# A change to a kernel

A Trainium2 kernel in Tile. Each change is traced through the code before it is run; then its result is given, and at the end why.

## The inputs

From the reference program:

~~~python
D_MODEL = 1024
BATCH = 1
SEQ = 128
DEPTH = 1
DEC_BATCH = 1
DEC_SEQ = 512
PAST_LEN = 128
GRID_W = 64
D_A = 512
NH_A = 4
DH_A = D_A // NH_A
CHUNK = 128
D_B = 512
CONV_W = 31
D_FF = 2816
FFN_CONV = 3
N_MOD = 6
SPLIT_SIZES = (D_A, D_A, D_A, D_A, NH_A, NH_A, NH_A, NH_A, 2 * D_B, D_MODEL, D_MODEL)
IN_COLS = 4 * D_A + 4 * NH_A + 2 * D_B + 2 * D_MODEL
FORGET_BIAS = 3.0
EPS = 1e-6
kernel_name = "hybrid_mlstm_conformer_dit_step"
_first_inputs = setup_inputs
_narrow_inputs = setup_inputs
~~~

The reference program's inputs, by name, type and shape:

~~~text
x_prompt: float32 [1, 128, 1024]
x_sample: float32 [1, 512, 1024]
c: float32 [1, 1024]
state_C: float32 [1, 1, 2, 4, 128, 128]
state_n: float32 [1, 1, 2, 4, 128]
state_m: float32 [1, 1, 2, 4]
c_ctx: float32 [1024]
w_ada: float32 [1, 1024, 6144]
b_ada: float32 [1, 6144]
norm1_g: float32 [1, 1024]
w_in: float32 [1, 1024, 5136]
b_in: float32 [1, 5136]
mlstm_norm_g: float32 [1, 512]
w_proj_a: float32 [1, 512, 1024]
conv_dw_w: float32 [1, 31, 512]
conv_dw_b: float32 [1, 512]
conv_ln_g: float32 [1, 512]
conv_ln_b: float32 [1, 512]
w_proj_b: float32 [1, 512, 1024]
w_out: float32 [1, 1024, 1024]
norm2_g: float32 [1, 1024]
w_up: float32 [1, 1024, 5632]
ffn_dw_w: float32 [1, 3, 3, 2816]
ffn_dw_b: float32 [1, 2816]
w_down: float32 [1, 2816, 1024]
final_norm_g: float32 [1024]
~~~

## The kernel

This version passes the check below. Parts that the changes do not touch are left out, as marked.

~~~python
from contextlib import ExitStack
import numpy as np
import concourse.bass as bass
import concourse.tile as tile
from concourse import mybir
from concourse._compat import with_exitstack
F32 = mybir.dt.float32
F32R = mybir.dt.float32r
BF16 = mybir.dt.bfloat16
AF = mybir.ActivationFunctionType
ALU = mybir.AluOpType
P = 128
D = 1024
KD = D // P
NCTX = 128
NLAT = 512
T = NCTX + NLAT
TH = T // 2
NH = 4
NCH = T // P
CONV_W = 31
PADW = 15
TF = 656
D_FF = 2816
NF = D_FF // P
NFH = NF // 2
GRID_W = 64
ROWP = GRID_W + 1
NROW = NLAT // GRID_W
GF = NCTX + 1 + NROW * ROWP
EPS = 1e-6
QS = float(P) ** -0.5
BIG = 1e30
_COLS = {}
_n = 0
for _name, _w in [("c", 16), ("b_ada", 48), ("norm1_g", 8), ("b_q", 4), ("b_k", 4), ("b_o", 4), ("b_gi", 1),
                  ("b_gf", 1), ("b_ua", 4), ("b_ub", 4), ("b_ga", 8), ("b_gb", 8), ("mlstm_g", 4),
                  ("conv_b", 4), ("ln_g", 4), ("ln_b", 4), ("conv_w", 4 * CONV_W), ("norm2_g", 8),
                  ("ffn_b", NF), ("ffn_w", NF * 9), ("final_g", 8), ("m0", 1)]:
    _COLS[_name] = (_n, _n + _w)
    _n += _w
NCOLS = _n
NSEL = 128 + 128 + 4 + 8 + 8
NMASK = 2 * 128
UPS = [list(range(0, NFH + 1)), list(range(NFH + 1, NF))]
DNS = [list(range(0, NFH)), list(range(NFH, NF))]
NA = 38
NA2 = 21
NACT2 = 10
NAD = 4
HOLE = 600.0
NB = 15
NC2 = 11
SLACK = 450.0
ROOM = 400.0
COLD = 0.0
TL = 384
SLACK_FFN = -1000.0
MARGIN = 0.0
NFST = 256
NAD1 = 6
NST = 3
NWT = 3
FIRST = [("u", 0), ("u", 4), ("g", 0), ("k", 0)]
ORDER = [("u", 0), ("g", 0), ("k", 0), ("q", 0), ("k", 1), ("q", 1), ("u", 1), ("v", 0), ("u", 2), ("u", 3),
         ("k", 2), ("q", 2), ("k", 3), ("q", 3), ("v", 1), ("o", 0), ("o", 1), ("o", 2), ("o", 3)]
BRANCH = [(w[0], int(w[1])) for w in
          "g0 g1 a0 a1 g2 a2 g3 a3 b0 b1 g4 a4 b2 g5 a5 b3 g6 a6 b4 g7 a7 b5 b6 b7".split()]
def _blocks():
    b = []
    held = {0: 2, 1: 3}
    for k in range(KD):
        b += [(nm, k, m) for nm, m in FIRST]
    for nm, m in ORDER:
        if nm == "v":
            held[len(b) // GB] = len(b) // GB + NWT
            held[len(b) // GB + 1] = 0
            b += [("v", k, 2 * m + i) for k in range(KD) for i in range(2)]
        else:
            for mm in (m, m + 4) if nm == "u" else (m,):
                if (nm, mm) not in FIRST:
                    b += [(nm, k, mm) for k in range(KD)]
    for nm, m in BRANCH:
        if nm == "g":
            b += [(n, k, m) for n in ("ga", "gb") for k in range(KD)]
        else:
            b += [("p" + nm, k, m) for k in range(4)]
    b += [("woA", k, m) for m in range(2) for k in range(KD - 1)] + [("woA", KD - 1, m) for m in range(2)]
    b += [("woA", k, m) for m in range(2, 8) for k in range(KD)]
    b += [("woB", k, m) for m in range(8) for k in range(KD)]
    for nm in ("upA", "upB"):
        b += [(nm, k, m) for k in range(KD) for m in (0, NF)] + [(nm, k, 1) for k in range(KD)]
    b += [("up", k, NF + 1) for k in range(KD)]
    for i, (fs, ks) in enumerate(zip(UPS, DNS)):
        for f in fs[2:] if i == 0 else fs:
            b += [("up", k, f) for k in range(KD)]
            b += [("up", k, NF + f) for k in range(KD)]
        for nm, npre in (("dn", 0),) if i == 0 else (("dnA", 3), ("dnB", 0)):
            b += [(nm, f, m) for m in range(npre) for f in ks[:-1]]
            b += [(nm, ks[-1], m) for m in range(npre)]
            b += [(nm, f, m) for m in range(npre, 8) for f in ks]
    return b, held
GB = 8
BLOCKS, HELD = _blocks()
NSTART = 2
NGRP = -(-len(BLOCKS) // GB)
class _Timed:
    def __init__(self, eng, order, key):
        self._eng, self._order, self._key = eng, order, key
    def __getattr__(self, name):
        fn = getattr(self._eng, name)
        def call(*args, **kw):
            ops = [a for a in (*args, *kw.values()) if hasattr(a, "tensor")]
            if self._key == "V":
                self._order.before(ops)
            self._order.issue(self._key, name, ops, args, kw)
            return fn(*args, **kw)
        return call
class _Order:
    LAT = 150.0
    SETS = {AF.Sqrt: 0, AF.Exp: 1, AF.Tanh: 1, AF.Ln: 2, AF.Gelu_apprx_tanh: 3}
    def __init__(self):
        self.free = {"Q": 1700.0}
        self.ready = {}
        self.side = []
        self.bg = {}
        self.line = None
        self.filling = False
        self.table = None
        self.hold = False
        self.slack = SLACK
        self.used = {}
        self.rings = {}
        self.avail = {}
    @property
    def now(self):
        return self.free.get("PE", 0.0)
    @staticmethod
    def _size(ap):
        n = 1
        for d in ap.shape[1:]:
            n *= d
        return n
# ... lines 144 to 168 left out
    def issue(self, key, name, ops, args, kw):
        out, ins = ops[0], ops[1:]
        acc = kw.get("accum_out")
# ... lines 172 to 184 left out
        if self.line is not None and key in ("V", "S", "G"):
            self.line[0] = max(self.line[0], done)
    def ring(self, key, tile_, bufs):
        names = self.rings.setdefault(key, [])
        names.append(tile_.tensor.name)
        if len(names) > bufs:
            self.avail[names[-1]] = self.used.get(names[-1 - bufs], 0.0)
        return tile_
    def force(self, t):
        while not t[2]:
            self._go(t)
    def before(self, ops):
        while self.idle_work() and not self.filling:
            t = max(self.ready.get(a.tensor.name, 0.0) for a in ops[1:] or ops)
            if t < self.free.get("V", 0.0) + HOLE:
                break
            self.fill()
    def spawn(self, gen):
        t = [0.0, gen, False]
        self.side.append(t)
        self._go(t)
        return t
    def _go(self, t):
        outer, self.line = self.line, t
        t[0] = self.now
        try:
            wait = next(t[1])
            t[0] = max(t[0] if wait is None else wait, self.now + 50.0)
        except StopIteration:
            t[2] = True
            self.side.remove(t)
        self.line = outer
    def until(self, *tiles):
        while True:
            t = max(self.ready.get(a.tensor.name, 0.0) for a in tiles) + MARGIN
            if t <= self.now:
                return
            yield t
    def room(self, key):
        while self.free.get(key, 0.0) > self.now + ROOM:
            yield self.free[key] - ROOM
    def step(self):
        for t in list(self.side):
            if not t[2] and t[0] <= self.now:
                self._go(t)
        while self.idle_work() and self.free.get("V", 0.0) < self.now + (SLACK if min(self.bg) < 20 else self.slack):
            self.fill()
    def finish_one(self):
        first = min((s for s in self.side if s is not self.line), key=lambda s: s[0])
        self.free["PE"] = max(self.now, first[0])
        self._go(first)
        self.step()
    def finish(self, *tasks):
        for t in tasks:
            while not t[2]:
                self.finish_one()
    def idle_work(self):
        return any(lane < 20 or not self.hold for lane in self.bg)
    def later(self, tag, fn, lane=0):
        self.bg.setdefault(lane, []).append((tag, fn))
    def fill(self):
        outer, self.line = self.line, None
        self.filling = True
        lane = min(self.bg, key=lambda k: k // 10)
        work = self.bg.pop(lane)
        work.pop(0)[1]()
        if work:
            self.bg[lane] = work
        self.line = outer
        self.filling = False
    def waits(self, tag):
        return any(t == tag for work in self.bg.values() for t, _ in work)
    def need(self, tag):
        while self.waits(tag):
            self.fill()
@with_exitstack
# ... lines 261 to 276 left out
):
    nc = tc.nc
    od = _Order()
    V, S, G, PE, Q = (_Timed(e, od, k) for e, k in ((nc.vector, "V"), (nc.scalar, "S"), (nc.gpsimd, "G"),
                                                    (nc.tensor, "PE"), (nc.sync, "Q")))
    cp = ctx.enter_context(tc.tile_pool(name="cp", bufs=1))
    ap = ctx.enter_context(tc.tile_pool(name="ap", bufs=NA))
    sp = ctx.enter_context(tc.tile_pool(name="sp", bufs=NST))
    wp = ctx.enter_context(tc.tile_pool(name="wp", bufs=NWT))
    sm = ctx.enter_context(tc.tile_pool(name="sm", bufs=2))
    pools = {}
    def psum_pools(nmm, nps):
        if pools:
            pools["stack"].close()
        pools["stack"] = st = ExitStack()
        pools["nmm"], pools["nps"] = nmm, nps
        od.rings.clear()
        pools["mm"] = st.enter_context(tc.tile_pool(name=f"mm{nmm}", bufs=nmm, space=bass.MemoryType.PSUM))
        pools["ps"] = st.enter_context(tc.tile_pool(name=f"ps{nps}", bufs=nps, space=bass.MemoryType.PSUM))
    psum_pools(2, 4)
    ctx.enter_context(tc.manual_schedule())
    first = ExitStack()
    adp = first.enter_context(tc.tile_pool(name="adp", bufs=2 * NAD1))
    def A(shape, dt=F32, name="a"):
        return ap.tile(shape, dt, tag="A", name=name)
    def small(shape, name):
        if shape[1] >= 64:
            return A(shape, name=name)
        return sm.tile(shape, F32, tag=name, name=name)
    def mm_ps():
        return od.ring("mm", pools["mm"].tile([P, 2, 512], F32, tag="mm", name="mm"), pools["nmm"])
    def ps():
        return od.ring("ps", pools["ps"].tile([P, 512], F32, tag="ps", name="ps"), pools["nps"])
    def halves(t):
        return t[:, 0:T].rearrange("p (h n) -> p h n", h=2)
    HALF = [slice(0, TH), slice(TH, T)]
    cols = cp.tile([P, NCOLS], F32, name="cols")
    sel = cp.tile([P, NSEL], F32, name="sel")
    ident = sel[:, 0:128]
    adasel = sel[:, 128:256]
    sel8 = sel[:, 260:268]
    def col(name, i=0):
        a = _COLS[name][0] + i
        return cols[:, a:a + 1]
    def colr(name):
        a, b = _COLS[name]
        return cols[:, a:b]
    bidx = {b: i for i, b in enumerate(BLOCKS)}
    stage = {}
    ready = {}
    lines = {}
    def load(g):
        if g in stage or g in ready or g >= NGRP:
            return
        t = od.ring("st", sp.tile([P, GB * P], F32, tag="st", name="wst"), NST)
        Q.dma_start(t, w_d[g])
        stage[g] = t
    def prep(g):
        if g in ready or g >= NGRP:
            return
        load(g)
        src = stage.pop(g)
        hi = od.ring("wh", wp.tile([P, GB * P], F32R, tag="wh", name="wh"), NWT)
        lo = od.ring("wl", wp.tile([P, GB * P], F32R, tag="wl", name="wl"), NWT)
        def parts():
            yield from od.until(src)
            S.activation(hi, src, AF.Copy)
            yield
            V.tensor_sub(lo, src, hi.bitcast(F32))
        ready[g] = (hi, lo)
        lines[g] = od.spawn(parts())
    state = {"g": -1}
    def W(b, width=P):
        g, o = divmod(bidx[b], GB)
        if g > state["g"]:
            state["g"] = g
            held = HELD.get(g)
            for gg in range(g, g + NWT if held is None else held):
                prep(gg)
            if g >= NSTART:
                for gg in range(g + NWT, g + NWT + NST - 1):
                    load(gg)
        if g in lines:
            od.force(lines.pop(g))
        hi, lo = ready[g]
        return hi[:, o * P:o * P + width], lo[:, o * P:o * P + width]
    def three(out, whl, xhl, first, last, shared=0):
        (wh, wl), (xh, xl) = whl, xhl
        for i, (o, s) in enumerate(out):
            PE.matmul(o, lhsT=wh, rhs=xh[:, s], start=first and (i, shared) != (0, 2), stop=False)
        od.step()
        for o, s in out:
            PE.matmul(o, lhsT=wh, rhs=xl[:, s], start=False, stop=False)
        od.step()
        for i, (o, s) in enumerate(out):
            PE.matmul(o, lhsT=wl, rhs=xh[:, s], start=False, stop=last and (i, shared) != (0, 1))
        od.step()
    def mtile(mat, m, ks, xs, pt=None, first=True, last=True):
        pt = mm_ps() if pt is None else pt
        outs = [(pt[:, h, 0:TH], HALF[h]) for h in range(2)]
        for i, k in enumerate(ks):
            three(outs, W((mat, k, m)), xs[i], first and i == 0, last and i == len(ks) - 1)
        return pt
    def views(pt, t, rows=slice(0, P)):
        if isinstance(pt, list):
            return [(a[rows], t[:, s]) for a, s in pt]
        return [(pt[rows, :, 0:TH], halves(t))]
    def split(src, name, hi=None, lo=None):
        hi = A([P, T], F32R, name + "h") if hi is None else hi
        lo = A([P, T], F32R, name + "l") if lo is None else lo
        S.activation(hi, src, AF.Copy)
        V.tensor_sub(lo, src, hi.bitcast(F32))
        return hi, lo
    ones32 = cp.tile([P, 32], F32, name="ones32")
    V.memset(ones32, 1.0)
    epsc = cp.tile([P, 1], F32, name="epsc")
    V.memset(epsc, EPS)
    bgrp = T // 4
    def colsum_into(pc, tile_, n, first, last):
        for g in range(4):
            PE.matmul(pc[32 * g:32 * g + 32, 0:n], lhsT=ones32, rhs=tile_[:, g * n:(g + 1) * n],
                      start=first, stop=last, tile_position=(0, 32 * g))
    def bcast(r, n):
        out = []
        for h in range(2):
            pt = ps()
            for j in range(2):
                g = 2 * h + j
                PE.matmul(pt[:, j * n:(j + 1) * n], lhsT=sel[:, 256 + g:257 + g].to_broadcast([P, P]), rhs=r,
                          start=True, stop=True)
            out.append(pt[:, 0:2 * n])
        return out
    def rstd(src, w, scale, name):
        y = small([P, w], name + "y")
        S.activation(y, src, AF.Sqrt, scale=scale, bias=epsc)
        v = small([P, w], name + "v")
        V.tensor_scalar(v, src, scale, EPS, op0=ALU.mult, op1=ALU.add)
        V.reciprocal(y, y)
        t = small([P, w], name + "t")
        V.tensor_mul(t, y, y)
        V.scalar_tensor_tensor(t, t, -0.5, v, op0=ALU.mult, op1=ALU.mult)
        V.scalar_tensor_tensor(y, t, 1.5, y, op0=ALU.add, op1=ALU.mult)
        return y
    def sqrt_table():
        t = small([P, 1], "warm")
        S.activation(t, epsc, AF.Sqrt)
# ... lines 423 to 431 left out
    def ada1_load(j):
        t = [adp.tile([P, 4, 256], F32, tag="ad1", name="adst") for _ in range(2)]
        for i in range(2):
            Q.dma_start(t[i], ada1_d[j, :, 4 * i:4 * i + 4, :])
        adst[j] = t
# ... lines 437 to 453 left out
    sc_pad = cp.tile([P, KD, 32], F32, name="sc_pad")
    V.memset(sc_pad, 0.0)
    V.tensor_scalar(sc_pad[:, :, 0:2], th.rearrange("p (k c) -> p k c", c=2), 0.5, None, op0=ALU.mult)
    mods = cp.tile([P, 48, 2], F32, name="mods")
    sc1p = cp.tile([P, 8], F32, name="sc1p")
    V.tensor_scalar(sc1p, colr("b_ada")[:, 8:16], 1.0, None, op0=ALU.add)
    halfc = cp.tile([P, 40], F32, name="halfc")
    HC = {}
    o = 0
    for nm in ("b_ua", "b_ub", "b_o", "mlstm_g", "ln_g", "ln_b", "b_ga", "b_gb"):
# ... lines 464 to 468 left out
    def hcol(name, i):
        return halfc[:, HC[name] + i:HC[name] + i + 1]
    a1 = cp.tile([P, 8, 2], F32, name="a1")
# ... lines 472 to 532 left out
        for i, (nm, m) in enumerate(FIRST):
# ... lines 534 to 536 left out
    def tile_of(nm, m):
        return pu[FIRST.index((nm, m))] if (nm, m) in FIRST else mtile(nm, m, range(KD), hs)
    def glu(m):
        pa = tile_of("u", m)
        y = A([P, T], name="gy")
        for src, dst in views(pa, y):
            S.activation(dst, src, AF.Identity, scale=0.5, bias=hcol("b_ua", m))
        pb = tile_of("u", m + 4)
        t = A([P, T], name="gt")
        for src, dst in views(pb, t):
# ... lines 547 to 551 left out
    def glu_out(m, t, y, g):
        yield from od.until(t)
        V.scalar_tensor_tensor(g[:, 0:NCTX], t[:, 0:NCTX], 1.0, y[:, 0:NCTX], op0=ALU.add, op1=ALU.mult)
        V.scalar_tensor_tensor(g[:, NCTX + PADW:T + PADW], t[:, NCTX:T], 1.0, y[:, NCTX:T],
                               op0=ALU.add, op1=ALU.mult)
        add_conv(m, g)
    z = [None] * 4
    MID = CONV_W // 2
    def conv_tap(m, g, j):
        d = j - MID
        w = col("conv_w", m * CONV_W + j)
        if d == 0:
            z[m] = A([P, TF], name="z")
            V.tensor_scalar(z[m], g, w, col("conv_b", m), op0=ALU.mult, op1=ALU.add)
        else:
            a, b = max(0, -d), TF - max(0, d)
            V.scalar_tensor_tensor(z[m][:, a:b], g[:, a + d:b + d], w, z[m][:, a:b],
                                   op0=ALU.mult, op1=ALU.add)
    def add_conv(m, g):
        for j in [MID] + [j for j in range(CONV_W) if j != MID]:
            od.later("conv", lambda m=m, g=g, j=j: conv_tap(m, g, j), 10 + m % 2)
        conv_in.append(m)
    conv_in = []
    modp = cp.tile([P, 32, 2, 2], F32, name="modp")
    cb = []
    def ada_cond():
        for c in range(2):
            for i in range(2):
                t = A2([P, 512], name="cb")
                Q.dma_start(t, crow_d[c:c + 1, 512 * i:512 * i + 512].to_broadcast([P, 512]))
                e = A2([P, 512], name="cbt")
                S.activation(e, t, AF.Tanh, scale=0.5)
                cb.append(t)
                od.later("cond", lambda t=t, e=e: V.scalar_tensor_tensor(t, e, 1.0, t, op0=ALU.add, op1=ALU.mult), 20)
    adq = {}
    def ada_load(n):
        if n < 64:
            t, i = divmod(n, 2)
            st = adp2.tile([P, 512], F32, tag="ad", name="ad")
            Q.dma_start(st, ada2_d[t, :, 512 * i:512 * i + 512])
            adq[n] = st
    def ada_tile(n, c):
        t, i = divmod(n, 2)
        if n not in adq:
            ada_load(n)
        st = adq[n]
        junk = sm.tile([P, 512], BF16, tag="junk", name="junk", bufs=2)
        V.scalar_tensor_tensor(junk, st, 0.5, cb[2 * c + i], op0=ALU.mult, op1=ALU.mult,
                               accum_out=modp[:, t, i, c:c + 1])
        if c == 1:
            adq.pop(n)
            ada_load(n + NAD)
    def ada_done(a, b):
        V.tensor_add(mods[:, 16 + a:16 + b, :], modp[:, a:b, 0, :], modp[:, a:b, 1, :])
        V.tensor_add(mods[:, 16 + a:16 + b, :], mods[:, 16 + a:16 + b, :],
                     colr("b_ada")[:, 16 + a:16 + b].unsqueeze(2).to_broadcast([P, b - a, 2]))
    mid = ExitStack()
    mc = mid.enter_context(tc.tile_pool(name="mc", bufs=1))
    bp = mid.enter_context(tc.tile_pool(name="bp", bufs=NB))
    cp2 = mid.enter_context(tc.tile_pool(name="cp2", bufs=NC2))
    vp = mid.enter_context(tc.tile_pool(name="vp", bufs=2 * NCH))
    P1 = P + 1
    def B(shape, name):
        return bp.tile(shape, F32, tag="B", name=name)
    def C2(shape, name):
        return cp2.tile(shape, F32, tag="C", name=name)
    kT = {}
    qT = {}
    bqs = cp.tile([P, 4], F32, name="bqs")
    V.tensor_scalar(bqs, colr("b_q"), QS, None, op0=ALU.mult)
    def kq_tile(nm, m):
        pt = tile_of(nm, m)
        t = A([P, T], name=nm)
        for src, dst in views(pt, t):
            if nm == "k":
                S.activation(dst, src, AF.Identity, bias=col("b_k", m))
            else:
                S.activation(dst, src, AF.Identity, scale=QS, bias=bqs[:, m:m + 1])
        (kT if nm == "k" else qT)[m] = t
# ... lines 631 to 633 left out
    for p in range(2):
        for c in range(NCH):
            t = vp.tile([P, 2, P1], F32, tag="v", name="va")
# ... lines 637 to 639 left out
    def v_tile(p):
        for c in range(NCH):
            o = mm_ps()[:, 0, 0:256]
            tok = slice(c * P, (c + 1) * P)
            for k in range(KD):
                three([(o, slice(0, 256))], (hs[k][0][:, tok], hs[k][1][:, tok]), W(("v", k, 2 * p), 256),
                      k == 0, k == KD - 1)
            V.tensor_tensor(va[p, c][:, :, 0:P], o.rearrange("p (a b) -> p a b", a=2),
                            vb[:, 256 * p:256 * p + 256].rearrange("p (a b) -> p a b", a=2), op=ALU.add)
        vdone.append(p)
    GR = 64
    FW, BW = slice(0, 4), slice(32, 36)
    ca = mc.tile([P, NCH, P], F32, name="ca")
    ej = mc.tile([P, NCH, GR], F32, name="ej")
    decb = mc.tile([P, 8, NCH], F32, name="decb")
    ones64 = mc.tile([GR, P], F32, name="ones64")
    V.memset(ones64, 1.0)
    MR = A([P, T], F32R, name="MR")
    IR = A([P, T], F32R, name="IR")
    def gates(pg):
        gi = A([GR, T], name="gi")
        for src, dst in views(pg, gi, slice(0, GR)):
            S.activation(dst, src, AF.Identity, bias=col("b_gi")[0:GR])
        az = A([GR, T], name="az")
        for src, dst in views(pg, az, slice(GR, P)):
            S.activation(dst, src, AF.Abs, bias=col("b_gf")[GR:P])
        lf = A([GR, T], name="lf")
        for src, dst in views(pg, lf, slice(GR, P)):
            V.tensor_scalar(dst, src, col("b_gf")[GR:P], 0.0, op0=ALU.add, op1=ALU.min)
        S.activation(az, az, AF.Exp, scale=-1.0)
        S.activation(az, az, AF.Ln, bias=1.0)
# ... lines 671 to 679 left out
        M = A([GR, T], name="M")
# ... lines 681 to 730 left out
        for src, dst in ((M, MR), (inter, IR)):
# ... lines 732 to 745 left out
        pt = ps()
        PE.matmul(pt[:, 0:8 * NCH], lhsT=ones64, rhs=dg.rearrange("p a b -> p (a b)"), start=True, stop=True)
        V.tensor_copy(decb.rearrange("p a b -> p (a b)"), pt[:, 0:8 * NCH])
    Ca = mc.tile([P, 8, P + 1], F32, name="Ca")
# ... lines 750 to 752 left out
    maskb = mc.tile([P, 2, 4, P], BF16, name="maskb")
    for d in range(2):
        V.tensor_copy(maskb[:, d], mk0[:, d * P:(d + 1) * P].unsqueeze(1).to_broadcast([P, 4, P]))
    identb = mc.tile([P, P], BF16, name="identb")
    V.tensor_copy(identb, ident)
    selM = mc.tile([P, 8], F32R, name="selM")
# ... lines 759 to 762 left out
    PR = {}
# ... lines 764 to 807 left out
    def scan(p, d):
# ... lines 809 to 811 left out
        row = 32 * d
        def pre(c, last):
            V.tensor_mul(E[c][:, d], kq[c][:, 1], E[c][:, d])
            if last:
                return None
            kw = C2([P, 2, P], "kw")
            for i, h in enumerate(hd):
                V.tensor_scalar(kw[:, i, :], kq[c][:, 0, i, :], ca[:, c, GR + row + h:GR + row + h + 1], None,
                                op0=ALU.mult)
            return kw
        kw = pre(order[0], False)
        for n, c in enumerate(order):
# ... lines 824 to 845 left out
            rd = sm.tile([P, 2], F32, tag="rd", name="rd", bufs=4)
# ... lines 847 to 864 left out
    def square(p, c):
        yield from od.until(hf_[p, c])
        sq = C2([P, 2, P], "hsq")
        for i in range(2):
            S.activation(sq[:, i, :], hf_[p, c][:, i, :], AF.Square, accum_out=sa_[p][:, c, i:i + 1])
# ... lines 870 to 872 left out
        while not all(t[2] for t in t_sq[p]):
# ... lines 874 to 876 left out
        while any(h not in sgo for h in hd):
# ... lines 878 to 917 left out
    def conv_norm():
        while len(conv_in) < 4 or od.waits("conv"):
            yield
        yield from od.until(*z)
# ... lines 922 to 948 left out
        while not all(t[2] for t in ts_):
# ... lines 950 to 964 left out
        hi, lo = zs[m] = A([P, T], F32R, "zh"), A([P, T], F32R, "zl")
# ... lines 966 to 970 left out
    def gate_tile(nm, m):
        pt = mtile(nm, m, range(KD), hs)
        t = A2([P, T], name=nm) if m in (2, 3) else A([P, T], name=nm)
        S.activation(halves(t), pt[:, :, 0:TH], AF.Tanh, scale=0.5, bias=hcol("b_" + nm, m))
        sgt[nm, m] = t
    def o_tile(m):
        pt = mtile("o", m, range(KD), hs)
        t = A([P, T], name="sgo")
        S.activation(halves(t), pt[:, :, 0:TH], AF.Tanh, scale=0.5, bias=hcol("b_o", m))
        V.tensor_scalar(t, t, 1.0, hcol("mlstm_g", m), op0=ALU.add, op1=ALU.mult)
        sgo[m] = t
    t_gates = t_ml = None
    for nm, m in ORDER:
# ... lines 984 to 997 left out
    def A2(shape, dt=F32, name="b"):
        return ap2.tile(shape, dt, tag="B", name=name)
    def close_mid():
# ... lines 1001 to 1004 left out
        ap2 = ctx.enter_context(tc.tile_pool(name="ap2", bufs=NA2))
        adp2 = ctx.enter_context(tc.tile_pool(name="adp2", bufs=NAD))
# ... lines 1007 to 1009 left out
        for n in range(64):
# ... lines 1011 to 1013 left out
            for n1, a, b in ((15, 0, 8), (47, 8, 24), (63, 24, 32)):
                if n == n1:
                    od.later(tag, lambda a=a, b=b: ada_done(a, b), 20)
    def project(m, nm, src):
        pt = mtile(nm, m, range(4), src)
        t = sgt["ga" if nm == "pa" else "gb", m]
        V.scalar_tensor_tensor(halves(t), halves(t), 1.0, pt[:, :, 0:TH], op0=ALU.add, op1=ALU.mult)
    for nm, m in BRANCH:
# ... lines 1022 to 1036 left out
    def pieces(s):
        return [(c, max(a, s.start), min(b, s.stop)) for c, a, b in ((0, 0, NCTX), (1, NCTX, T))
                if max(a, s.start) < min(b, s.stop)]
    def mhalf(mat, m, ks, xs, s, pt=None, first=True, last=True):
        pt = mm_ps()[:, 0, 0:s.stop - s.start] if pt is None else pt
        for i, k in enumerate(ks):
            three([(pt, s)], W((mat, k, m)), xs[i], first and i == 0, last and i == len(ks) - 1)
        return pt
    def residual(xj, pt, gate, s):
        for c, a, b in pieces(s):
            V.scalar_tensor_tensor(xj[:, a:b], pt[:, a - s.start:b - s.start], gate[:, c:c + 1], xj[:, a:b],
                                   op0=ALU.mult, op1=ALU.add)
    x2 = []
    for m in range(8):
        t = A([P, T], name="x2")
        Q.dma_start(t, xT[m])
        x2.append(t)
    def square_sum(m, s, sums, name):
        sq = A([P, s.stop - s.start], name=name)
        S.activation(sq, x2[m][:, s], AF.Square)
        if m in (0, KD - 1):
            sums.append(sq)
            return
        yield from od.until(sq)
        V.tensor_add(sums[0], sums[0], sq)
    def sums_in(sums, adds, n):
        while not all(t[2] for t in adds):
            yield
        pc = ps()
        for i in range(2):
            yield from od.until(sums[i])
            colsum_into(pc, sums[i], n, i == 0, i == 1)
        return pc[:, 0:n]
    def bcast_part(r):
        pt = ps()
        n = r.shape[1]
        for g in range(4):
            PE.matmul(pt[:, g * n:(g + 1) * n], lhsT=sel[:, 256 + g:257 + g].to_broadcast([P, P]), rhs=r,
                      start=True, stop=True)
        return pt[:, 0:4 * n]
    a2 = cp.tile([P, 8, 2], F32, name="a2")
    h2 = []
    def norm2(h, sums, adds):
        pc = yield from sums_in(sums, adds, TH // 4)
        if h == 0:
# ... lines 1082 to 1095 left out
        while not all(t[2] for t in ts_):
            yield
        od.hold = h == 0
# ... lines 1099 to 1113 left out
    g1h = cp.tile([P, 8, 2], F32, name="g1h")
    V.tensor_scalar(g1h, mods[:, 16:24, :], 0.5, None, op0=ALU.mult)
    t_n2 = []
    for h in range(2):
        sums, adds = [], []
        mat, s = ("woA", "woB")[h], HALF[h]
        pts = [mhalf(mat, m, range(KD - 1), mg, s, last=False) for m in range(2 if h == 0 else 0)]
        for m in range(8):
            if m < len(pts):
                pt = mhalf(mat, m, [KD - 1], mg[KD - 1:], s, pt=pts[m], first=False)
            else:
                pt = mhalf(mat, m, range(KD), mg, s)
            residual(x2[m], pt, g1h[:, m, :], s)
            adds.append(od.spawn(square_sum(m, s, sums, "sq2")))
        t_n2.append(od.spawn(norm2(h, sums, adds)))
    gb_ = []
    for i in range(2):
        t = A([P, TF], name=f"gbuf{i}")
        G.memset(t, 0.0)
        gb_.append(t)
    g2c = mods[:, 40:48, :]
    def lat_rows(t):
        return t[:, NCTX + 1:GF].rearrange("p (r w) -> p r w", w=ROWP)
    acts = {}
    def ffn_tap(f, g, acc, i):
        L0 = NCTX + 1
        dh, dw = TAPS[i]
        if dh == 0 and dw == 0:
            V.tensor_scalar(acc[:, 0:GF], g[:, 0:GF], col("ffn_w", 9 * f + 4), col("ffn_b", f),
                            op0=ALU.mult, op1=ALU.add)
            return
        off = dh * ROWP + dw
        if dh == 0:
            a, b = max(0, -dw), GF - max(0, dw)
        else:
            a, b = max(L0, L0 - dh * ROWP), min(GF, GF - dh * ROWP)
            b = min(b, GF - off)
        V.scalar_tensor_tensor(acc[:, a:b], g[:, a + off:b + off], col("ffn_w", 9 * f + 4 + 3 * dh + dw),
                               acc[:, a:b], op0=ALU.mult, op1=ALU.add)
    TAPS = [(0, 0)] + [(dh, dw) for dh in (0, -1, 1) for dw in (-1, 0, 1) if dh or dw]
    accs = {}
    t_act = {}
    def ffn_gate(f, pgt):
        od.need(("ffn", f - 2))
        g = gb_[f % 2]
        S.activation(g[:, 0:NCTX], pgt[:, 0, 0:NCTX], AF.Copy)
        S.activation(lat_rows(g)[:, 0:3, 0:GRID_W], pgt[:, 0, NCTX:TH].rearrange("p (r w) -> p r w", w=GRID_W), AF.Copy)
        S.activation(lat_rows(g)[:, 3:8, 0:GRID_W], pgt[:, 1, 0:TH].rearrange("p (r w) -> p r w", w=GRID_W), AF.Copy)
        accs[f] = acc = A([P, TF], name="acc")
        for i in range(9):
            od.later(("ffn", f), lambda i=i: ffn_tap(f, g, acc, i), f % 2)
    def ffn_out(f, pvt):
        while od.waits(("ffn", f)):
            yield
        acc = accs.pop(f)
        yield from od.until(acc)
        ge = A([P, T], name="ge")
        S.activation(ge[:, 0:NCTX], acc[:, 0:NCTX], AF.Gelu_apprx_tanh)
        S.activation(ge[:, NCTX:T].rearrange("p (r w) -> p r w", w=GRID_W), lat_rows(acc)[:, :, 0:GRID_W],
                     AF.Gelu_apprx_tanh)
        yield
        V.tensor_mul(halves(ge), halves(ge), pvt[:, :, 0:TH])
        if f in range(0, NACT2) or f in range(NFH + 1, NFH + 1 + NACT2):
            hi, lo = A2([P, T], F32R, "ah"), A2([P, T], F32R, "al")
        else:
            hi, lo = A([P, T], F32R, "acth"), A([P, T], F32R, "actl")
        yield
        S.activation(hi, ge, AF.Copy)
        yield
        V.tensor_sub(lo, ge, hi.bitcast(F32))
        acts[f] = (hi, lo)
    def ffn_act(f, pvt):
        t_act[f] = od.spawn(ffn_out(f, pvt))
    def ffn_tile(f):
        ffn_gate(f, mtile("up", f, range(KD), h2))
        if f - 2 in t_act:
            od.finish(t_act[f - 2])
        ffn_act(f, mtile("up", NF + f, range(KD), h2))
    def act(f):
        od.finish(t_act[f])
        return acts[f]
    def dn(fn, mat, m, fs, *args, **kw):
        pt = kw.pop("pt", None)
        first, last = kw.pop("first", True), kw.pop("last", True)
        for i, f in enumerate(fs):
            pt = fn(mat, m, [f], [act(f)], *args, pt=pt, first=first and i == 0, last=last and i == len(fs) - 1)
        return pt
    od.slack = SLACK_FFN
    first3 = [0, NF, 1]
    pts = [mm_ps() for _ in first3]
    for h in range(2):
        mat, rng = ("upA", "upB")[h], HALF[h]
        for j in range(KD):
            while (h, j) not in h2_in:
                od.finish_one()
            for pt, m in zip(pts[:2], first3):
                mhalf(mat, m, [j], [h2[j]], rng, pt=pt[:, h, 0:TH], first=j == 0, last=j == KD - 1)
        if h == 1:
            ffn_gate(0, pts[0])
            ffn_act(0, pts[1])
        mhalf(mat, 1, range(KD), h2, rng, pt=pts[2][:, h, 0:TH])
    ffn_gate(1, pts[2])
    ffn_act(1, mtile("up", NF + 1, range(KD), h2))
    for f in UPS[0][2:]:
        if f == NACT2 - 2:
            od.need("g2")
        ffn_tile(f)
    ks = DNS[0]
    od.finish(t_act[UPS[0][-1]])
    for m in range(8):
        pt = dn(mtile, "dn", m, ks)
        for h in range(2):
            residual(x2[m], pt[:, h, 0:TH], g2c[:, m, :], HALF[h])
    for f in ks:
        acts.pop(f)
    for f in UPS[1]:
        ffn_tile(f)
    ks = DNS[1]
    PARTS = [slice(0, TL), slice(TL, T)]
    def final(h, sums, adds):
        s = PARTS[h]
        n = (s.stop - s.start) // 4
        pc = yield from sums_in(sums, adds, n)
        r3 = rstd(pc, n, 1.0 / D, "rs")
        yield
        yield from od.until(r3)
        rb = bcast_part(r3)
        if h == 0:
            for j in range(KD):
                V.scalar_tensor_tensor(x2[j][:, s], x2[j][:, s], col("final_g", j), rb, op0=ALU.mult, op1=ALU.mult)
                Q.dma_start(yT[j, :, s], x2[j][:, s])
                yield
            return
        for j in range(0, KD, 2):
            t = A([P, 2, 4 * n], name="yo")
            for i in range(2):
                V.scalar_tensor_tensor(t[:, i, :], x2[j + i][:, s], col("final_g", j + i), rb,
                                       op0=ALU.mult, op1=ALU.mult)
            Q.dma_start(yT[j:j + 2, :, s].rearrange("j p n -> p j n"), t)
    for h in range(2):
        mat, s = ("dnA", "dnB")[h], PARTS[h]
        sums, adds = [], []
        npre = 3 if h == 0 else 0
        pts = [dn(mhalf, mat, m, ks[:-1], s, last=False) for m in range(npre)]
        for m in range(8):
            if m < npre:
                pt = dn(mhalf, mat, m, ks[-1:], s, pt=pts[m], first=False)
            else:
                pt = dn(mhalf, mat, m, ks, s)
            residual(x2[m], pt, g2c[:, m, :], s)
            adds.append(od.spawn(square_sum(m, s, sums, "sq3")))
        t_f = od.spawn(final(h, sums, adds))
    od.finish(t_f)
    pools["stack"].close()
def _columns(v):
    v = np.asarray(v)
    r = v.reshape(-1, v.shape[-1] // P, P)
    return np.transpose(r, (2, 0, 1)).reshape(P, -1)
def _layout(inputs):
# ... lines 1273 to 1280 left out
    at = 0
    for nm, w in (("q", 512), ("k", 512), ("v", 512), ("o", 512), ("if", 4), ("ff", 4), ("ib", 4), ("fb", 4),
                  ("u", 1024), ("ga", 1024), ("gb", 1024)):
        o[nm] = slice(at, at + w)
        at += w
    cols = np.zeros((P, NCOLS), dt)
    def put(name, v):
        s = _COLS[name]
        cols[:, s[0]:s[1]] = v
# ... lines 1290 to 1292 left out
    for nm in ("q", "k", "o", "ga", "gb"):
# ... lines 1294 to 1344 left out
    for nm, key in (("wo", "w_out"), ("up", "w_up"), ("dn", "w_down")):
# ... lines 1346 to 1349 left out
    for i, (nm, k, m) in enumerate(BLOCKS):
        w[i] = mats[nm][k * P:(k + 1) * P, m * P:(m + 1) * P]
    a["w"] = np.ascontiguousarray(np.transpose(w.reshape(NGRP, GB, P, P), (0, 2, 1, 3))).reshape(NGRP, P, GB * P)
    C = f["state_C"][0, 0].reshape(8, P, P)
# ... lines 1354 to 1356 left out
_INS = ["xT", "cols", "crow", "sel", "mask", "vbias", "ada1", "ada2", "w", "cst"]
_OUTS = [("yT", (KD, P, T)), ("ocst", (P, 8, P + 1)), ("om", (64, 1))]
def kernel(**inputs):
# ... lines 1360 to 1364 left out
    for name in _INS:
        a = np.ascontiguousarray(lay[name])
        arrays[f"in_{name}"] = a
        args.append(nc.dram_tensor(f"in_{name}", a.shape, mybir.dt.from_np(a.dtype), kind="ExternalInput").ap())
    for name, shape in _OUTS:
        args.append(nc.dram_tensor(f"out_{name}", shape, F32, kind="ExternalOutput").ap())
# ... lines 1371 to 1384 left out
~~~

## The check

Each version is built for the chip and then run in the instruction-level simulator with its race detector on. The run must end, and the outputs must be finite and agree with the reference within bounds. A version can fail by a data race, a semaphore race, a deadlock, NaN or inf, wrong values, a read of memory that it has not written, or a refusal by the build. The simulator fills memory that was never written with NaN and refuses most reads of bytes that still belong to an earlier tile. Tile gives a tile its slot at its first write; tiles of one tag take their slots in the order in which the code first writes them, while other ready work may be reordered; a deadlock over slots is found when the kernel is built.

## Change 1, to the kernel above

~~~diff
--- before.py
+++ after.py
@@ -42,11 +42,15 @@
 NCOLS = _n
 NSEL = 128 + 128 + 4 + 8 + 8
 NMASK = 2 * 128
-UPS = [list(range(0, NFH + 1)), list(range(NFH + 1, NF))]
-DNS = [list(range(0, NFH)), list(range(NFH, NF))]
+ROUNDS = [list(range(6 * r, 6 * r + 6)) for r in range(3)]
+LASTF = list(range(18, NF))
+UPS = [list(range(0, 7)), list(range(7, 13)), list(range(13, 19)), list(range(19, NF))]
+NPR = 3
+FORMS = ["A11", "S1", "S2", "A12", "S3", "S4", "A22"]
+READS = [("S1", "S3", "A22"), ("A11", "S2", "A12", "S3", "S4")]
+FW_ = NPR * P
 NA = 38
 NA2 = 21
-NACT2 = 10
 NAD = 4
 HOLE = 600.0
 NB = 15
@@ -91,19 +95,35 @@
     for nm in ("upA", "upB"):
         b += [(nm, k, m) for k in range(KD) for m in (0, NF)] + [(nm, k, 1) for k in range(KD)]
     b += [("up", k, NF + 1) for k in range(KD)]
-    for i, (fs, ks) in enumerate(zip(UPS, DNS)):
+    pairs = {}
+    for i, fs in enumerate(UPS):
         for f in fs[2:] if i == 0 else fs:
             b += [("up", k, f) for k in range(KD)]
             b += [("up", k, NF + f) for k in range(KD)]
-        for nm, npre in (("dn", 0),) if i == 0 else (("dnA", 3), ("dnB", 0)):
-            b += [(nm, f, m) for m in range(npre) for f in ks[:-1]]
-            b += [(nm, ks[-1], m) for m in range(npre)]
-            b += [(nm, f, m) for m in range(npre, 8) for f in ks]
-    return b, held
+        if i < len(ROUNDS):
+            ev, od_ = ROUNDS[i][0::2], ROUNDS[i][1::2]
+            for q in range(4):
+                pairs[len(b) // GB] = (i, q)
+                for m in (2 * q + 1, 2 * q):
+                    n = [("dn", k, m) for k in ev] + [("dn", k, m) for k in od_]
+                    b += n + n[:GB - len(n)]
+        else:
+            for nm, npre in (("dnA", 3), ("dnB", 0)):
+                b += [(nm, f, m) for m in range(npre) for f in LASTF[:-1]]
+                b += [(nm, LASTF[-1], m) for m in range(npre)]
+                b += [(nm, f, m) for m in range(npre, 8) for f in LASTF]
+    return b, held, pairs
 GB = 8
-BLOCKS, HELD = _blocks()
+BLOCKS, HELD, PAIRS = _blocks()
 NSTART = 2
 NGRP = -(-len(BLOCKS) // GB)
+UNITS = []
+for _g in range(NGRP):
+    if _g in PAIRS:
+        UNITS += [("f", _g, _j) for _j in range(len(FORMS))]
+    elif _g - 1 not in PAIRS:
+        UNITS.append(("c", _g, 0))
+UNIT_AT = {_u: _i for _i, _u in enumerate(UNITS)}
 class _Timed:
     def __init__(self, eng, order, key):
         self._eng, self._order, self._key = eng, order, key
@@ -325,12 +345,20 @@
     stage = {}
     ready = {}
     lines = {}
-    def load(g):
-        if g in stage or g in ready or g >= NGRP:
+    live = {}
+    raws = {}
+    def load(g, must=True):
+        if g in stage or g in ready or g in raws or g >= NGRP:
             return
+        while len(live) >= NST:
+            if not must:
+                return
+            od.force(next(t for t in lines.values() if not t[2]))
         t = od.ring("st", sp.tile([P, GB * P], F32, tag="st", name="wst"), NST)
-        Q.dma_start(t, w_d[g])
+        n = 2 * FW_ if g in PAIRS or g - 1 in PAIRS else GB * P
+        Q.dma_start(t[:, 0:n], w_d[g, :, 0:n])
         stage[g] = t
+        live[g] = 1 if n == GB * P else len(READS[g not in PAIRS])
     def prep(g):
         if g in ready or g >= NGRP:
             return
@@ -343,33 +371,109 @@
             S.activation(hi, src, AF.Copy)
             yield
             V.tensor_sub(lo, src, hi.bitcast(F32))
+            live.pop(g)
         ready[g] = (hi, lo)
         lines[g] = od.spawn(parts())
+    sums_, form_at = {}, {}
+    def prep_form(g, j):
+        u = ("f", g, j)
+        if u in form_at:
+            return
+        for gg in (g, g + 1):
+            if gg not in raws:
+                load(gg)
+                raws[gg] = stage.pop(gg)
+        t2, t1 = raws[g], raws[g + 1]
+        a21, a22, a11, a12 = t2[:, 0:FW_], t2[:, FW_:2 * FW_], t1[:, 0:FW_], t1[:, FW_:2 * FW_]
+        tag = ("wh", "wl")[UNIT_AT[u] % 2]
+        w = od.ring(tag, wp.tile([P, GB * P], F32R, tag=tag, name=tag), NWT)
+        hi, lo = w[:, 0:FW_], w[:, 512:512 + FW_]
+        nm = FORMS[j]
+        def parts():
+            yield from od.until(t1, t2)
+            if nm[0] == "A":
+                src = {"A11": a11, "A12": a12, "A22": a22}[nm]
+            else:
+                while nm in ("S2", "S4") and (g, {"S2": "S1", "S4": "S2"}[nm]) not in sums_:
+                    yield
+                src = sums_[g, nm] = A([P, FW_], name="sf")
+                if nm == "S1":
+                    V.tensor_add(src, a21, a22)
+                else:
+                    x, y = {"S2": (sums_.get((g, "S1")), a11), "S3": (a11, a21), "S4": (a12, sums_.get((g, "S2")))}[nm]
+                    V.tensor_sub(src, x, y)
+                if nm in ("S2", "S4"):
+                    sums_.pop((g, {"S2": "S1", "S4": "S2"}[nm]))
+                if nm in ("S3", "S4"):
+                    sums_.pop((g, nm))
+                yield
+            S.activation(hi, src, AF.Copy)
+            yield
+            V.tensor_sub(lo, src, hi.bitcast(F32))
+            for gg in (g, g + 1):
+                if nm in READS[gg - g]:
+                    live[gg] -= 1
+                    if not live[gg]:
+                        live.pop(gg)
+        if nm == "A22":
+            raws.pop(g), raws.pop(g + 1)
+        form_at[u] = (hi, lo)
+        lines[u] = od.spawn(parts())
+    def ahead(i):
+        room = 2 * NWT
+        while i < len(UNITS):
+            kind, g, j = UNITS[i]
+            room -= 2 if kind == "c" else 1
+            if room < 0:
+                break
+            if kind == "c":
+                prep(g)
+            else:
+                prep_form(g, j)
+            i += 1
+        n = 0
+        while i < len(UNITS) and n < NST - 1:
+            kind, g, j = UNITS[i]
+            for gg in (g,) if kind == "c" else (g, g + 1):
+                if n < NST - 1 and gg not in raws:
+                    load(gg, False)
+                    n += 1
+            i += 1 if kind == "c" else len(FORMS) - j
+    def form(g, j):
+        u = ("f", g, j)
+        ahead(UNIT_AT[u])
+        od.force(lines.pop(u))
+        return form_at[u]
     state = {"g": -1}
     def W(b, width=P):
         g, o = divmod(bidx[b], GB)
         if g > state["g"]:
             state["g"] = g
             held = HELD.get(g)
-            for gg in range(g, g + NWT if held is None else held):
-                prep(gg)
-            if g >= NSTART:
-                for gg in range(g + NWT, g + NWT + NST - 1):
-                    load(gg)
+            if g < NSTART or held is not None:
+                for gg in range(g, g + NWT if held is None else held):
+                    prep(gg)
+                if g >= NSTART:
+                    for gg in range(g + NWT, g + NWT + NST - 1):
+                        load(gg)
+            else:
+                ahead(UNIT_AT["c", g, 0])
         if g in lines:
             od.force(lines.pop(g))
         hi, lo = ready[g]
         return hi[:, o * P:o * P + width], lo[:, o * P:o * P + width]
-    def three(out, whl, xhl, first, last, shared=0):
+    def three(out, whl, xhl, first, last, shared=0, again=False):
         (wh, wl), (xh, xl) = whl, xhl
         for i, (o, s) in enumerate(out):
-            PE.matmul(o, lhsT=wh, rhs=xh[:, s], start=first and (i, shared) != (0, 2), stop=False)
+            PE.matmul(o, lhsT=wh, rhs=xh[:, s], start=first and (i, shared) != (0, 2), stop=False,
+                      skip_group_check=again)
         od.step()
         for o, s in out:
-            PE.matmul(o, lhsT=wh, rhs=xl[:, s], start=False, stop=False)
+            PE.matmul(o, lhsT=wh, rhs=xl[:, s], start=False, stop=False, skip_group_check=again)
         od.step()
         for i, (o, s) in enumerate(out):
-            PE.matmul(o, lhsT=wl, rhs=xh[:, s], start=False, stop=last and (i, shared) != (0, 1))
+            PE.matmul(o, lhsT=wl, rhs=xh[:, s], start=False, stop=last and (i, shared) != (0, 1),
+                      skip_group_check=again)
         od.step()
     def mtile(mat, m, ks, xs, pt=None, first=True, last=True):
         pt = mm_ps() if pt is None else pt
@@ -1138,10 +1242,6 @@
     def ffn_tap(f, g, acc, i):
         L0 = NCTX + 1
         dh, dw = TAPS[i]
-        if dh == 0 and dw == 0:
-            V.tensor_scalar(acc[:, 0:GF], g[:, 0:GF], col("ffn_w", 9 * f + 4), col("ffn_b", f),
-                            op0=ALU.mult, op1=ALU.add)
-            return
         off = dh * ROWP + dw
         if dh == 0:
             a, b = max(0, -dw), GF - max(0, dw)
@@ -1160,7 +1260,8 @@
         S.activation(lat_rows(g)[:, 0:3, 0:GRID_W], pgt[:, 0, NCTX:TH].rearrange("p (r w) -> p r w", w=GRID_W), AF.Copy)
         S.activation(lat_rows(g)[:, 3:8, 0:GRID_W], pgt[:, 1, 0:TH].rearrange("p (r w) -> p r w", w=GRID_W), AF.Copy)
         accs[f] = acc = A([P, TF], name="acc")
-        for i in range(9):
+        S.activation(acc[:, 0:GF], g[:, 0:GF], AF.Identity, scale=col("ffn_w", 9 * f + 4), bias=col("ffn_b", f))
+        for i in range(1, 9):
             od.later(("ffn", f), lambda i=i: ffn_tap(f, g, acc, i), f % 2)
     def ffn_out(f, pvt):
         while od.waits(("ffn", f)):
@@ -1173,15 +1274,48 @@
                      AF.Gelu_apprx_tanh)
         yield
         V.tensor_mul(halves(ge), halves(ge), pvt[:, :, 0:TH])
-        if f in range(0, NACT2) or f in range(NFH + 1, NFH + 1 + NACT2):
+        if f in LASTF:
             hi, lo = A2([P, T], F32R, "ah"), A2([P, T], F32R, "al")
+            yield
+            S.activation(hi, ge, AF.Copy)
+            yield
+            V.tensor_sub(lo, ge, hi.bitcast(F32))
+            acts[f] = (hi, lo)
+            return
+        yield
+        yield from pair_forms(f, ge)
+    xf, ges, xlive = {}, {}, [0]
+    def x_form(p, nm, src):
+        if xlive[0] < (NA2 if g2_in else NA2 - 4):
+            t = A2([P, 2, TH], F32R, "xf")
+            xlive[0] += 1
+            xa2.append(p // 3)
         else:
-            hi, lo = A([P, T], F32R, "acth"), A([P, T], F32R, "actl")
-        yield
-        S.activation(hi, ge, AF.Copy)
-        yield
-        V.tensor_sub(lo, ge, hi.bitcast(F32))
-        acts[f] = (hi, lo)
+            t = A([P, 2, TH], F32R, "xf")
+        S.activation(t[:, 0, :], src, AF.Copy)
+        yield
+        V.tensor_sub(t[:, 1, :], src, t[:, 0, :].bitcast(F32))
+        xf[p, nm] = (t[:, 0, :], t[:, 1, :])
+    xa2, g2_in = [], []
+    def pair_forms(f, ge):
+        p = f // 2
+        b1, b2 = ge[:, HALF[0]], ge[:, HALF[1]]
+        if f % 2 == 0:
+            t = A([P, 2, TH], name="tf")
+            V.tensor_sub(t[:, 0, :], b2, b1)
+            ges[p] = (ge, t)
+            yield from x_form(p, "B11", b1)
+            yield from x_form(p, "T1", t[:, 0, :])
+            return
+        while (p, "T1") not in xf:
+            yield
+        ge0, t = ges.pop(p)
+        u = A([P, 2, TH], name="tg")
+        V.tensor_sub(t[:, 1, :], b2, t[:, 0, :])
+        V.tensor_sub(u[:, 0, :], b2, ge0[:, HALF[1]])
+        V.tensor_sub(u[:, 1, :], b1, t[:, 1, :])
+        for nm, src in (("T2", t[:, 1, :]), ("B21", b1), ("T3", u[:, 0, :]), ("B22", b2), ("T4", u[:, 1, :])):
+            yield from x_form(p, nm, src)
     def ffn_act(f, pvt):
         t_act[f] = od.spawn(ffn_out(f, pvt))
     def ffn_tile(f):
@@ -1214,21 +1348,48 @@
         mhalf(mat, 1, range(KD), h2, rng, pt=pts[2][:, h, 0:TH])
     ffn_gate(1, pts[2])
     ffn_act(1, mtile("up", NF + 1, range(KD), h2))
-    for f in UPS[0][2:]:
-        if f == NACT2 - 2:
+    dn_groups = {v: g for g, v in PAIRS.items()}
+    def dn_round(r):
+        fs = ROUNDS[r]
+        for f in fs:
+            od.finish(t_act[f])
+        if r == 0:
             od.need("g2")
-        ffn_tile(f)
-    ks = DNS[0]
-    od.finish(t_act[UPS[0][-1]])
-    for m in range(8):
-        pt = dn(mtile, "dn", m, ks)
-        for h in range(2):
-            residual(x2[m], pt[:, h, 0:TH], g2c[:, m, :], HALF[h])
-    for f in ks:
-        acts.pop(f)
-    for f in UPS[1]:
-        ffn_tile(f)
-    ks = DNS[1]
+            g2_in.append(True)
+        shared = None
+        for q in range(4):
+            g, m1, m2 = dn_groups[r, q], 2 * q, 2 * q + 1
+            ab = mm_ps()
+            if q % 2 == 0:
+                shared = mm_ps()
+            pa, pb, pd = ab[:, 0, 0:TH], ab[:, 1, 0:TH], shared[:, q % 2, 0:TH]
+            for pt, wn, xn, opens, outs in (
+                    (pa, "A11", "B11", True, [(m1, 0)]),
+                    (pb, "S1", "T1", True, [(m2, 1)]),
+                    (pa, "S2", "T2", False, [(m1, 1)]),
+                    (pd, "A12", "B21", True, [(m1, 0)]),
+                    (pa, "S3", "T3", False, [(m2, 1)]),
+                    (pb, "S4", "B22", False, [(m1, 1)]),
+                    (pa, "A22", "T4", False, [(m2, 0)])):
+                hi, lo = form(g, FORMS.index(wn))
+                for i in range(NPR):
+                    o = slice(i * P, (i + 1) * P)
+                    three([(pt, slice(0, TH))], (hi[:, o], lo[:, o]), xf[fs[2 * i] // 2, xn],
+                          opens and i == 0, i == NPR - 1, again=not opens)
+                form_at.pop(("f", g, FORMS.index(wn)))
+                for m, h in outs:
+                    residual(x2[m], pt, g2c[:, m, :], HALF[h])
+        for k in [k for k in xf if k[0] // 3 == r]:
+            xf.pop(k)
+        n = xa2.count(r)
+        xlive[0] -= n
+        xa2[:] = [v for v in xa2 if v != r]
+    for i, fs in enumerate(UPS):
+        for f in fs[2:] if i == 0 else fs:
+            ffn_tile(f)
+        if i < len(ROUNDS):
+            dn_round(i)
+    ks = LASTF
     PARTS = [slice(0, TL), slice(TL, T)]
     def final(h, sums, adds):
         s = PARTS[h]
~~~

### Trace

1. Hunks in order.
- Constants: ROUNDS (f 0-17 in sixes), LASTF = 18..21, four UPS lists, FW_ = 384; NACT2 removed.
- `_blocks`: per round and q, two padded weight groups (m = 2q+1, then 2q); PAIRS, UNITS.
- `load`: `live` counter on tag "st" (3 slots), partial DMA of 768 columns.
- `prep_form`, `ahead`, `form`: form tiles on tags wh/wl (3 slots each), "sf" tiles on tag A.
- `W`, `three`: `ahead` path, `skip_group_check`.
- `ffn_tap`, `ffn_gate`: centre tap moves to ScalarE.
- `ffn_out`, `x_form`, `pair_forms`: x forms on A2 (21 slots) or A (38).
- `dn_round`: seven products in PSUM tag "mm".

2. Group alignment. Every up, woA and woB section is a multiple of 8 blocks; BRANCH gives 8×16 + 16×4 = 192. A dn group is 6 + 2 = 8 blocks. So `pairs[len(b) // GB]` names a whole group g (m = 2q+1), and g+1 holds m = 2q. The final section has 2×32 blocks. Padded duplicates shift `bidx` for "dn", but `W` is never called with "dn" now. Columns 0:384 hold even k and 384:768 odd k, so a21, a22 come from t2 and a11, a12 from t1. Block i matches `xf[fs[2*i]//2]`: round 1, i = 0 gives f = 6, p = 3.

3. Algebra. B11 and B12 are the halves of the even f, B21 and B22 those of the odd f. T1 = B12−B11, T2 = B22−T1, T3 = B22−B12, T4 = B21−T2. S1 = a21+a22, S2 = S1−a11, S3 = a11−a21, S4 = a12−S2.
- (m1,0) receives P1 = A11·B11 and A12·B21, which is C11.
- (m1,1) receives pa = P1+S2T2 and pb = S1T1+S4B22. The B11 terms are A11+S2−S1 = 0. B12: S1−S2 = A11. B22: S2+S4 = A12. This is C12.
- (m2,1) receives S1T1 and P1+S2T2+S3T3. B11: 0. B12: S1−S2−S3 = a21. B22: S2+S3 = a22. This is C22.
- (m2,0) receives P1+S2T2+S3T3+A22T4. B11: A11+S2−a22 = a21. B12: −S2−S3+a22 = 0. B22: S2+S3−a22 = 0. B21: a22. This is C21.
`residual` is linear with gate row m and `pieces(HALF[h])`, so adding the partials separately is right. The hi/lo split keeps the error near fp32 level.

4. PSUM bits. pa is bank 0 of `ab`, pb bank 1, pd one bank of `shared`. Can a start=True clear pa's bits before it is reopened? The Trainium skill, "PSUM — Partial Sum Buffer", states that a first matmul clears only the bank holding its output, that the last flag has no effect, and that a synchronised read in the middle of a group is allowed. The pb and pd openings hit other banks, so `again` matmuls accumulate. Each `residual` read is traced before the next write to that tile, which makes it a tracked write-after-read dependency. Each output is 320 fp32, inside one bank.

5. PSUM slots. `pts = [mm_ps() for _ in first3]` needs 3 slots, and 4 would leave no bank for `ps`; the call that sets this is left out. With 3 slots, in round 0: `finish(t_act[0..5])` has traced the readers of pvt 5. pvt 6 may still be unread, because lane items run only through `fill`. Allocation order: gate6, pvt6, ab0, shared0, ab1. ab0 takes pvt5's slot, shared0 takes gate6's slot (read in `ffn_gate`). ab1's first write needs a free slot: ab0's last reader, the residual to (m2,0), is traced before it. At q=2, `shared1` is first written at A12, after shared0's last read in q=1. At most pvt6, one ab and one shared are live, which is 3. This holds if slots come from a free pool. If they rotate strictly, ab1 waits for pvt6's `tensor_mul`. That multiply needs eight taps; `before` and `step` fill them as VectorE idles during q=0's 63 matmuls, so it is probably traced in time. The scheduling lines in `issue` and `cost` are left out.

6. Tags wh/wl. Classic groups take one of each, and forms alternate by `UNIT_AT` parity. With room 6, from classic gate6: gate, value, A11, S1, one on each tag, so 3 per tag. From value6: 2 + four forms, again 3 each. Six forms give 3+3. At the exit: S4, A22, c, c gives 3+3; A22, c, c gives at most 3. The window starts at the unit about to be used, so earlier units have all their matmuls traced. First-write order: form S2 may wait for S1's sum, but `form` forces lines in unit order and each reused slot is already released in trace order.

7. Tag st. `live[g]` is 3 for t2 and 5 for t1. t2's list omits S3's partner correctly: S1, S3 and A22 read a21 or a22. t1 is read by A11, S2, A12, S3 and S4. The decrement follows the last read in each `parts`. The fourth load: in `form(g, S2)` the window is S2, A12, S3, S4, A22, next A11. Live holds g, g+1 and the prefetched g+2. `load(g+3)` must wait and forces pending lines in insertion order: earlier ones, then S2, A12, S3, S4. After S4, g+1 is popped. Can a force spin? S2 waits on `sums_[g,"S1"]`, which S1's line, earlier in the dict, sets; S4 likewise on S2. `until` loops against `now`, but `force` in the passing `W` has that same shape and `issue` is left out. Here the slot is freed out of allocation order: g+3 would rotate onto g's slot, whose last reader A22 may not yet be traced. The slot freed is g+1's. With free-pool allocation this closes. With strict rotation the DMA sits on the Sync queue until A22's ScalarE and VectorE reads run; those do not depend on that DMA and precede next-A11's instructions when forced in order, though `step` could emit next A11 first.

8. Prefetch of popped groups. After `raws.pop(g)` at A22, could `load` reload g? The prefetch loop starts beyond the prepared units, and `prep_form` returns early on `form_at`. `form_at.pop` affects only used units, behind the window. No reload occurs. The DMA writes 0:768 and the forms read only 0:768; hi is 0:384 and lo 512:896, both written before the matmuls.

9. x forms. Each is 640 fp32, the size of a [P,T] tile. Round 0 needs 21, plus B11 and T1 of p=3. A2 takes 17 before `g2_in`, leaving 4 for the `cb` tiles, and the rest go to A. Later rounds cap at 21. LASTF: f=18 takes 2 A2 tiles uncounted during UPS[2] or round 2. Round 2 has p = 6, 7, 8. p=6's B11 and T1 went to A2 or A depending on timing. In round 1, xlive was 19 to 21: p=3's first two forms came either before `g2_in` (to A) or after (to A2). If p=6's pair is made during `dn_round(1)` or earlier with xlive = 19, both go to A2, and round 2 fills 21. Then "ah" of f=18 finds no slot until round-2 matmuls release tiles, in q=3. If `S.activation(hi, ge)` is traced earlier, ScalarE stalls ahead of the form copies those matmuls need, under `manual_schedule`. Timing decides it: ffn_out(6) must follow its taps, and `need("g2")` comes right after `finish(t_act[5])`, while lane-20 work is drained by `fill`, which prefers lanes 0 and 1. So taps of f=6 run first when g2 is still pending, yet `ffn_out(6)` advances only in `step`, after `g2_in` is set. B11 and T1 of p=3 then see 17 < 21 and go to A2: xlive 19, minus 17 leaves 2; round 1 reaches 21. p=6's pair is made during `dn_round(1)` with xlive = 21, so it goes to A. Round 2 then has 19 on A2, plus ah and al makes 21. It fits exactly. LASTF's other six follow the release.

10. Centre tap. ScalarE reads g[0:GF] right after its own copies; pads come from `G.memset`. Scale and bias are [128,1] pointers, which the Trainium skill, "ScalarE: Activation LUTs", allows. `need(("ffn", f-2))` still guards the reuse of g.

11. Weighing. Algebra, indices and bits close. The riskiest access is `A2([P, T], F32R, "ah")` for f=18, closed by the `xlive[0] <` cap sending p=6's pair to tag A; tag A and st pressure come next. A slot deadlock at build is possible, not certain. The forecast is a pass.

Verdict before the run: it passes the check (chance of passing: 62 in 100).

### Result

The version produced NaN or inf.

~~~text
output 0 (1, 128, 1024): relative error nan (under 2e-2 is asked for); farthest at (0, 0, 768): nan for 0.9763663411140442; 32768 of 131072 elements are not finite
output 1 (1, 512, 1024): relative error nan (under 2e-2 is asked for); farthest at (0, 0, 768): nan for -11.214035034179688; 65536 of 524288 elements are not finite
output 2 (1, 1, 2, 4, 128, 128): relative error 2.420e-06 (under 2e-2 is asked for); farthest at (0, 0, 1, 3, 38, 93): -11.661430358886719 for -11.661494255065918
output 3 (1, 1, 2, 4, 128): relative error 1.853e-06 (under 2e-2 is asked for); farthest at (0, 0, 1, 3, 38): 6.774599075317383 for 6.774627208709717
output 4 (1, 1, 2, 4): relative error 1.003e-06 (under 2e-2 is asked for); farthest at (0, 0, 1, 3): 1.3976688385009766 for 1.39766526222229
~~~

## Trying a fix

Outputs 0 and 1 hold NaN from column 768: 32768 is 128 tokens by 256 columns, and 65536 likewise is 256 tokens by 256 columns. That is exactly tiles j = 6 and 7 over `PARTS[0]`, tokens 0 to 383. The other columns are finite, so the sum of squares and `rb` are sound; those two `Q.dma_start(yT[j, :, s], ...)` were never traced. `final(0)` yields after each j, but `t_f` is overwritten at h = 1 and `od.finish(t_f)` drives only `final(1)` to its end. The old second half called `three` 8 x 11 = 88 times, 264 steps; `ks = LASTF` leaves 96, likely too few to carry `final(0)` to its end. A repair must keep and finish both tasks. Merely draining `final(0)` last could put its `rb` reads after `final(1)` takes a `ps` slot, so `final(1)` should wait first.

~~~diff
--- before.py
+++ after.py
@@ -1392,5 +1392,8 @@
     ks = LASTF
     PARTS = [slice(0, TL), slice(TL, T)]
+    t_fs = []
     def final(h, sums, adds):
+        while h and not t_fs[0][2]:
+            yield
         s = PARTS[h]
         n = (s.stop - s.start) // 4
@@ -1424,6 +1427,6 @@
             residual(x2[m], pt, g2c[:, m, :], s)
             adds.append(od.spawn(square_sum(m, s, sums, "sq3")))
-        t_f = od.spawn(final(h, sums, adds))
-    od.finish(t_f)
+        t_fs.append(od.spawn(final(h, sums, adds)))
+    od.finish(*t_fs)
     pools["stack"].close()
 def _columns(v):
~~~

`final(0)` now traces all eight stores before `final(1)` takes any `ps` slot, so the missing tiles are written and no slot cycle can arise between the two. The wait ends: `finish_one` advances the clock by at least 50 per turn, and `final(0)` depends on nothing in `final(1)`. No tile or slot is added. All other columns were already finite, though the message gives no error for them; a wrong value hidden behind the NaN is the remaining risk. Chance of passing: 90 in 100.

The patched version passed the check.

The run confirms that the tail now writes finite, correct outputs; the patched version was not run on a chip. Keeping both tasks for `od.finish(*t_fs)` cures the fault. The wait in `final(1)` guards against a slot cycle: `final(1)` traces all its reads of its own `rb` without a yield, so with too few `ps` slots they could stand on VectorE ahead of reads of the older `rb` that free the slot. The number of `ps` slots at the tail is set in left-out lines, and the patched version has both hunks, so its run does not show whether the wait is needed. "advances the clock by at least 50 per turn" is false: `max(self.now, first[0])` may leave it unchanged.

## Why change 1 failed

The rule comes from `_Order`: a spawned generator emits its remaining instructions only when something resumes it, and nothing drains `side` at the end of the kernel. A task that no `finish` or `force` names, and for which neither something driven to its end nor a loop that keeps resuming tasks waits, has no promise of completion, and an instruction it never reaches is absent from the program. The `square_sum` tasks of the tail are safe without being named, because `sums_in` waits for all of `adds` inside a `final` that must itself be finished.

Before the change the longer "dnB" pass protected `final(0)` by chance, through more `od.step()` calls. The exact stopping point rests on modelled times, which are partly left out. A chip would be harmed too (not run): the output bytes of the absent stores stay unwritten.

The trace in hindsight. No step visited `final` or `od.finish(t_f)`. Step 1's line "`dn_round`: seven products in PSUM tag "mm"" skips `ks = LASTF` in the same hunk. Step 2 counted "The final section has 2×32 blocks" and used that only for alignment, so the effect of the shorter tail went unchecked. The printed code exposes the hazard, though not the stopping point.

Step 9's "`ffn_out(6)` advances only in `step`, after `g2_in` is set" is false: `finish_one` also calls `_go` and `step` during `od.finish(t_act[f])`, before `g2_in`. "It fits exactly" therefore rested on assumed timing. The code behind the slot risks of steps 5, 7 and 9 is unchanged in the patched version, which built without deadlock, so none of them came true in it. The algebra of step 3 recounts correctly. Step 11's "The riskiest access is `A2([P, T], F32R, "ah")` for f=18" is false: the run failed on stores that step 11 did not weigh, so its forecast of a pass was wrong.

To carry over. When a change shortens the work that follows an `od.spawn`, list every spawned generator and check that a `finish` or `force` names it, or that a finished task or a loop that keeps resuming tasks waits until it is done. One that only happens to advance through `step` or during the `finish` of an unrelated task can lose its last instructions, output stores included.
